# A change to a kernel

A Trainium2 kernel in Tile. Each change is traced through the code before it is run; then its result is given, and at the end why.

## The inputs

From the reference program:

~~~python
D_MODEL = 1024
BATCH = 1
SEQ = 256
DEPTH = 4
N_MIXERS = 3
EPS = 1e-6
N_POOL_LAYERS = (DEPTH + 2) // 3
N_GDN_LAYERS = (DEPTH + 1) // 3
N_MLA_LAYERS = DEPTH // 3
POOL_WIDTH = 2 * D_MODEL
POOL_WINDOWS = (2, 4, 8, 16)
POOL_GROUP = POOL_WIDTH // len(POOL_WINDOWS)
GDN_HEADS = 8
GDN_DK = 128
GDN_DV = 256
GDN_CONV = 4
GDN_CHUNK = 64
GDN_QK = GDN_HEADS * GDN_DK
GDN_V = GDN_HEADS * GDN_DV
GDN_CONV_CH = 2 * GDN_QK + GDN_V
GDN_IN = 2 * GDN_QK + 2 * GDN_V + 2 * GDN_HEADS
MLA_HEADS = 16
MLA_NOPE = 128
MLA_ROPE = 64
MLA_V = 128
MLA_Q_LORA = 768
MLA_KV_LORA = 512
MLA_QK = MLA_NOPE + MLA_ROPE
MLA_WIDTH = MLA_HEADS * MLA_V
MLA_IN = MLA_Q_LORA + MLA_KV_LORA + MLA_ROPE + MLA_WIDTH
ROPE_THETA = 10000.0
Q_BLOCK = 128
kernel_name = "hybrid_pool_gdn_mla_trunk"
_drawn_inputs = setup_inputs
def setup_inputs(seed: int = 0) -> dict:
    key = jax.random.key(seed)
    ks = jax.random.split(key, 24)
    nrm = lambda k, shape, fan: jax.random.normal(k, shape, jnp.float32) * (fan ** -0.5)
    gain = lambda k, shape: 1.0 + 0.02 * jax.random.normal(k, shape, jnp.float32)
    nA, nB, nC = N_POOL_LAYERS, N_GDN_LAYERS, N_MLA_LAYERS
    x = jax.random.normal(ks[0], (BATCH, SEQ, D_MODEL), jnp.float32)
    positions = jnp.broadcast_to(jnp.arange(SEQ, dtype=jnp.int32)[None, :], (BATCH, SEQ))
    dt = jnp.exp(jax.random.uniform(ks[10], (nB, GDN_HEADS), jnp.float32,
                                    math.log(1e-3), math.log(1e-1)))
    return {
        "x": x,
        "positions": positions,
        "norm_g": gain(ks[1], (DEPTH, D_MODEL)),
        "pool_w_in": nrm(ks[2], (nA, D_MODEL, 2 * POOL_WIDTH), D_MODEL),
        "pool_w_grp": nrm(ks[3], (nA, len(POOL_WINDOWS), POOL_GROUP, POOL_GROUP), POOL_GROUP),
        "pool_scale": gain(ks[4], (nA, POOL_WIDTH)),
        "pool_w_out": nrm(ks[5], (nA, POOL_WIDTH, D_MODEL), POOL_WIDTH),
        "gdn_w_in": nrm(ks[6], (nB, D_MODEL, GDN_IN), D_MODEL),
        "gdn_conv": nrm(ks[7], (nB, GDN_CONV, GDN_CONV_CH), GDN_CONV),
        "gdn_a_log": jnp.log(jax.random.uniform(ks[8], (nB, GDN_HEADS), jnp.float32, 1.0, 16.0)),
        "gdn_dt_bias": dt + jnp.log(-jnp.expm1(-dt)),
        "gdn_norm_g": gain(ks[9], (nB, GDN_DV)),
        "gdn_w_out": nrm(ks[11], (nB, GDN_V, D_MODEL), GDN_V),
        "mla_w_in": nrm(ks[12], (nC, D_MODEL, MLA_IN), D_MODEL),
        "mla_q_norm_g": gain(ks[13], (nC, MLA_Q_LORA)),
        "mla_w_uq": nrm(ks[14], (nC, MLA_Q_LORA, MLA_HEADS * MLA_QK), MLA_Q_LORA),
        "mla_kv_norm_g": gain(ks[15], (nC, MLA_KV_LORA)),
        "mla_w_ukv": nrm(ks[16], (nC, MLA_KV_LORA, MLA_HEADS * (MLA_NOPE + MLA_V)), MLA_KV_LORA),
        "mla_w_out": nrm(ks[17], (nC, MLA_WIDTH, D_MODEL), MLA_WIDTH),
        "final_g": gain(ks[18], (D_MODEL,)),
    }
def setup_inputs(seed=0):
    import zlib
    import numpy as np
    out = dict(_drawn_inputs(seed))
    spreads = {}
    factors = {'pool_scale': 4.094,
     'gdn_norm_g': 5.452,
     'mla_q_norm_g': 8.0,
     'mla_kv_norm_g': 8.0,
     'final_g': 2.912}
    for name, (base, spread) in spreads.items():
        noise = np.random.default_rng([zlib.crc32(name.encode()), seed]).standard_normal(out[name].shape)
        drawn = base * np.exp(spread * noise) if base else spread * noise
        out[name] = __import__('jax').numpy.asarray(drawn.astype(out[name].dtype))
    for name, factor in factors.items():
        out[name] = (out[name] * factor).astype(out[name].dtype)
    return out
~~~

## The kernel

This version passes the check below. Parts that the changes do not touch are left out, as marked.

~~~python
from contextlib import ExitStack
import concourse.bass as bass
import concourse.tile as tile
from concourse import mybir
from concourse._compat import with_exitstack
from concourse.masks import make_identity
F32 = mybir.dt.float32
F32R = mybir.dt.float32r
BF16 = mybir.dt.bfloat16
I32 = mybir.dt.int32
AF = mybir.ActivationFunctionType
ALU = mybir.AluOpType
AX = mybir.AxisListType
P = 128
D = 1024
S = 256
NT = S // P
KD = D // P
CW = 512
CUT = 256
KU = 2
EPS = 1e-6
NEG = -1.0e30
POOL_W = 2048
WINDOWS = (2, 4, 8, 16)
GDN_H = 8
GDN_QK = 1024
GDN_V = 2048
MLA_H = 16
ROPE = 64
HALF = 32
NOPE = 128
Q_LORA = 768
KV_LORA = 512
PI_LO = 3.1415925
@with_exitstack
def trunk(ctx: ExitStack, tc: tile.TileContext, x, positions, norm_g, pool_w_in, pool_w_grp,
# ... lines 38 to 41 left out
    PSUM = bass.MemoryType.PSUM
    WARM = (5, 2)
    FREE = 4
    const = ctx.enter_context(tc.tile_pool(name="const", bufs=1))
    s4 = ctx.enter_context(tc.tile_pool(name="s4"))
    rawp = ctx.enter_context(tc.tile_pool(name="rawp", bufs=3))
    ring = ctx.enter_context(tc.tile_pool(name="ring", bufs=9))
    wa = ctx.enter_context(tc.tile_pool(name="wa"))
    wb = ctx.enter_context(tc.tile_pool(name="wb"))
    wh = ctx.enter_context(tc.tile_pool(name="wh"))
    gp = ctx.enter_context(tc.tile_pool(name="gp", bufs=1))
    sm = ctx.enter_context(tc.tile_pool(name="sm", bufs=2))
    acc = ctx.enter_context(tc.tile_pool(name="acc", space=PSUM))
    tps = ctx.enter_context(tc.tile_pool(name="tps", space=PSUM))
    aux = ctx.enter_context(tc.tile_pool(name="aux", space=PSUM))
    dram = ctx.enter_context(tc.tile_pool(name="dram", bufs=1, space=bass.MemoryType.DRAM))
    def big(name, *dims, dt=F32):
        return s4.tile([P, *dims], dt, tag="s4", name=name)
    def worka(name, *dims):
        return wa.tile([P, *dims], F32, tag="wa", name=name)
    def workb(name, *dims):
        return wb.tile([P, *dims], F32, tag="wb", name=name)
    def small(name, *dims, bufs=2):
        return sm.tile([P, *dims], F32, tag=name, name=name, bufs=bufs)
    def bank(pool, name):
        return pool.tile([P, CW], F32, tag=name, name=name)
    def later(*instructions):
        order = ExitStack()
        for ins in instructions:
            order.enter_context(tc.issue_after(ins))
        return order
    mark = {}
    ready = []
    held_back = {"free": 0, "after": []}
    def parted(a, n=P):
        if len(a.shape) == 3 and a.shape[2] != n:
            a = a.rearrange("p h s -> p (h s)")
        if len(a.shape) == 3:
            return a.rearrange("p h (a b) -> p h b a", b=2)
        return a.rearrange("p (g a b) -> p g b a", a=n // 2, b=2)
    def halves(a, n=P):
        if len(a.shape) == 3 and a.shape[2] != n:
            a = a.rearrange("p h s -> p (h s)")
        if len(a.shape) == 3:
            return a.rearrange("p h (b a) -> p h b a", b=2)
        return a.rearrange("p (g b a) -> p g b a", a=n // 2, b=2)
    def inorder(a, n=P):
        if len(a.shape) == 3 and a.shape[2] != n:
            a = a.rearrange("p h s -> p (h s)")
        if len(a.shape) == 3:
            return a.rearrange("p h (a b) -> p h a b", b=2)
        return a.rearrange("p (g a b) -> p g a b", a=n // 2, b=2)
    def woven(a, n=P):
        if len(a.shape) == 3 and a.shape[2] != n:
            a = a.rearrange("p h s -> p (h s)")
        if len(a.shape) == 3:
            return a.rearrange("p h (b a) -> p h a b", b=2)
        return a.rearrange("p (g b a) -> p g a b", a=n // 2, b=2)
    def weights(src, n, cols, raw=None, pool=(), gain=None):
        if raw is None:
            raw = rawp.tile([P, KU * CW], F32, tag="raw", name="raw")
# ... lines 103 to 111 left out
        for k in range(n):
            v = raw[:, k * cols:(k + 1) * cols]
            lo = ring.tile([P, CW], F32R, tag="wlo", name="wlo")[:, :cols]
            hi = ring.tile([P, CW], F32R, tag="whi", name="whi")[:, :cols]
# ... lines 116 to 128 left out
        mark.update(sp=dma.ins, act=a.ins)
# ... lines 130 to 132 left out
    def mm(o, lhs, rhs, start, stop, n=P):
        return nc.tensor.matmul(inorder(o, n), lhsT=lhs, rhs=woven(rhs, n), start=start,
                                stop=stop)
    def unpaired(o, ps, n=CW):
        return halves(o, n), parted(ps, n)
    def mm3(o, lhs, rhs, start, stop):
        mm(o, lhs[0], rhs[0], start, False)
        mm(o, lhs[0], rhs[1], False, False)
        return mm(o, lhs[1], rhs[0], False, stop)
    def project(src, ks, act, cols=CW, chan=False, tail=0, done=None, cuts=1,
                where="acc", pool=(), gain=None, block=None):
        first, last = ks[0][0], sum(ks[-1]) - 1
        def unit(k0, n):
            return weights(src(k0, n), n, cols,
                           pool=[a for a in range(n) if (k0 + a) % KD in pool],
                           gain=None if gain is None else gain[:, k0:k0 + n])
        if chan:
            banks = [bank(acc if where == "acc" else aux, where) for _ in range(2)]
            for k0, n in ks:
                parts = unit(k0, n)
                for j in range(n):
                    k = k0 + j
                    for c in range(cols // P):
                        w = [v[:, c * P:(c + 1) * P] for v in parts[j]]
                        o = banks[c // 2][:, (c % 2) * S:(c % 2 + 1) * S]
                        m = mm3(o, w, act(k, 0, S), k == first and c % 2 == 0,
                                k == last and c % 2 == 1)
            mark["strip"] = m.ins
            return banks
        width = cols // cuts
        banks = [[bank(acc, "acc") for _ in range(cuts)] for _ in range(NT)]
        def rows(t, c, k0, n, parts):
            o, sl = banks[t][c][:, :width], slice(c * width, (c + 1) * width)
            for x, y in ((0, 0), (0, 1), (1, 0)) if n == 1 else ((0, None), (1, 0)):
                for j in range(n):
                    k = k0 + j
                    for z in (0, 1) if y is None else (y,):
                        mm(o, act(k, t * P, P)[x], parts[j][z][:, sl],
                           k == first and x == z == 0, k == last and x == 1, block or width)
        held = []
        for u, (k0, n) in enumerate(ks):
            held.append((k0, n, ready.pop(0) if ready else unit(k0, n)))
            if u < len(ks) - tail:
                now, held = held, []
            elif u == len(ks) - 1:
                now = held
            else:
                continue
            for t in range(NT):
                for c in range(cuts):
                    for one in now:
                        rows(t, c, *one)
                    if done and u == len(ks) - 1:
                        done(t, c, banks[t][c][:, :width])
        return [b[0] for b in banks]
    def units(n):
        return [(k, KU) for k in range(0, n, KU)]
# ... lines 190 to 206 left out
    def sumsq(src, n, o, scale=1.0):
        junk = wh.tile([P, CW + 1], F32, tag="junk", name="junk", bufs=1)
        nc.scalar.activation(junk[:, :n], src, AF.Square, scale=scale, accum_out=o)
    class Split:
        def __init__(self, name, nk):
            self.name, self.nk, self.parts = name, nk, {}
        def part(self, b):
            if b not in self.parts:
                n = min(4, self.nk - 4 * b)
                if n == 4:
                    self.parts[b] = tuple(big(f"{self.name}{x}{b}", 4, S, dt=F32R) for x in "hl")
                else:
                    both = big(f"{self.name}{b}", 2, n, S, dt=F32R)
                    self.parts[b] = (both[:, 0], both[:, 1])
            return self.parts[b]
        def __call__(self, k, a, n):
            return tuple(v[:, k % 4, a:a + n] for v in self.part(k // 4))
        def many(self, k, nk, a, n):
            return tuple(v[:, k % 4:k % 4 + nk, a:a + n] for v in self.part(k // 4))
    xs = [const.tile([P, D + 1], F32, name=f"x{t}") for t in range(NT)]
# ... lines 227 to 242 left out
    def by_row(a, t):
        return a[0, t * P:(t + 1) * P, :].rearrange("(a b) c -> b a c", b=2)
    def load_x(t, c):
        sl = slice(c * CW, (c + 1) * CW)
        for b, queue in enumerate((nc.sync, nc.scalar if c == 0 else nc.sync)):
            queue.dma_start(out=xs[t][b * 64:(b + 1) * 64, sl], in_=by_row(x, t)[b, :, sl])
# ... lines 249 to 252 left out
    ones = const.tile([P, P], F32, name="ones")
    nc.vector.memset(ones, 1.0)
    neghalf = const.tile([P, 2], F32, name="neghalf")
    nc.gpsimd.memset(neghalf, -0.5)
    half = const.tile([P, 1], F32, name="half")
    nc.gpsimd.memset(half, 0.5)
    ident = const.tile([P, P], F32, name="ident")
# ... lines 260 to 262 left out
    def warming(n):
        ps = bank(tps, "tp")
        for _ in range(n):
            nc.tensor.matmul(ps[:, :P], lhsT=ones, rhs=ones, start=True, stop=True)
    warming(WARM[0])
    def gain_tile(row, between):
        g = gp.tile([P, D], F32, tag="gain", name="gain")
        for c in range(2):
            sl = slice(c * CW, (c + 1) * CW)
            nc.sync.dma_start(out=g[:, sl], in_=row[:, sl].to_broadcast([P, CW]))
            if c == 0 and between:
                between()
        return g
    class First:
        def __init__(self):
            self.hT = Split("hT", KD)
            self.gain = const.tile([P, KD], F32, name="gain0")
            self.rT = const.tile([P, S], F32, name="rT")
            self.rP = const.tile([P, 2, S], F32, name="rP")
            self.r = [const.tile([P, 1], F32, name=f"r{t}") for t in range(NT)]
        def columns(self):
            ps = bank(tps, "tp")
            nc.tensor.transpose(ps[:, :KD], grow, ident[:KD, :KD])
            nc.vector.tensor_copy(self.gain, ps[:, :KD])
        def feed(self, t, c):
            ps = bank(tps, "tp")
            for b in range(4):
                a = c * CW + b * P
                nc.tensor.transpose(ps[:, b * P:(b + 1) * P], xs[t][:, a:a + P], ident)
            return split_out((ps.rearrange("p (b s) -> p b s", b=4),
                              self.hT.many(4 * c, 4, t * P, P), None))
        def scales(self):
            ps = bank(aux, "aux")
            for t in range(NT):
                nc.gpsimd.tensor_tensor(out=self.r[t], in0=ms[t], in1=neghalf[:, :1], op=ALU.pow)
                d = workb("diag", P)
                nc.vector.tensor_scalar(d, ident, self.r[t], None, ALU.mult)
                tt = slice(t * P, (t + 1) * P)
                mm(ps[:, tt], ones, d, True, True)
                nc.tensor.matmul(ps[:, S:][:, tt], lhsT=ones, rhs=d, start=True, stop=True)
            nc.vector.tensor_copy(self.rT, ps[:, :S])
            nc.vector.tensor_copy(self.rP, ps[:, None, S:].to_broadcast([P, 2, S]))
    class Normed:
        def __init__(self, row, between=None):
            self.g, self.early = gain_tile(row, between), {}
        def begin(self, t, a):
            sl = slice(a, a + CUT)
            self.early[t, a] = wh.tile([P, CUT], F32, tag="hg", name="hg")
            nc.gpsimd.tensor_tensor(out=self.early[t, a], in0=xs[t][:, sl], in1=self.g[:, sl],
                                    op=ALU.mult)
        def rest(self, t):
# ... lines 314 to 317 left out
            for a in range(0, D, CW):
                h = wh.tile([P, CW], F32, tag="h", name="h")
# ... lines 320 to 330 left out
        def __init__(self, i, between=None):
            super().__init__(norm_g[i:i + 1, :], between)
            self.hT = Split("hT", KD)
        def feed(self, t):
            for c, h in enumerate(self.rest(t)):
                ps = bank(tps, "tp")
                for b in range(4):
                    nc.tensor.transpose(ps[:, b * P:(b + 1) * P], h[:, b * P:(b + 1) * P], ident)
                ins = split_out((ps.rearrange("p (b s) -> p b s", b=4),
                                 self.hT.many(4 * c, 4, t * P, P), None))
                if t == c == 0:
                    held_back["after"] = ins
            if t == 0:
                held_back.update(free=FREE, after=ins)
    def cols_of(w, c0, cols=CW):
        v = w.rearrange("(k p) c -> p k c", p=P)
        return lambda k0, n: v[:, k0:k0 + n, c0:c0 + cols]
    def heads_of(w, e, h0, nh, e0, ne):
        v = w.rearrange("(k p) (h e) -> p k h e", p=P, e=e)
        return lambda k0, n: v[:, k0:k0 + n, h0:h0 + nh, e0:e0 + ne]
    class Final(Normed):
        def __init__(self):
            super().__init__(final_g.rearrange("(a d) -> a d", a=1))
        def feed(self, t):
            y = self.rest(t) if final else [xs[t][:, :CW], xs[t][:, CW:D]]
            for c in range(2):
                sl = slice(c * CW, (c + 1) * CW)
                for b, queue in enumerate((nc.sync, nc.scalar if t else nc.sync)):
                    queue.dma_start(out=by_row(out, t)[b, :, sl], in_=y[c][b * 64:(b + 1) * 64])
    def layer_out(w, yT, ks, i, gain=None):
        def done(t, a, ps):
            n = ps.shape[1]
            xv, pv = unpaired(xs[t][:, a:a + n], ps, n)
            nc.vector.tensor_tensor(out=xv, in0=pv, in1=xv, op=ALU.add)
            part_done(t, a, n)
# ... lines 366 to 370 left out
        def last(t, c, ps):
            done(t, CW + c * CUT, ps)
            if c == 0:
                with later(mark.pop("sofar")):
                    nxt.begin(t, CW)
            else:
                nxt.feed(t)
# ... lines 378 to 380 left out
    colsT = const.tile([P, P], F32, name="colsT")
# ... lines 382 to 397 left out
    def col(name, i):
        return colsT[:, place[name] + i:place[name] + i + 1]
    corr = []
    def window_counts():
        cnt = workb("cnt", 16)
        cnti = const.tile([P, 16], I32, name="cnti")
        nc.gpsimd.iota(cnti, pattern=[[1, 16]], base=1, channel_multiplier=0)
        nc.vector.tensor_copy(cnt, cnti)
        nc.vector.reciprocal(cnt, cnt)
        for g, w in enumerate(WINDOWS):
            cg = const.tile([P, 16], F32, name=f"corr{g}")
            nc.vector.tensor_scalar(cg, cnt, float(w), None, ALU.mult)
            corr.append(cg)
    def pool_layer(i, j, hT):
# ... lines 412 to 414 left out
        order = (3, 2, 1, 0)
        def gate(g):
            chan = g != order[0]
            ks = LEAD if lead and not chan else units(KD)
            banks = project(cols_of(pool_w_in[j], POOL_W + g * CW), ks, hT, chan=chan, gain=gain)
            gs = [worka("gs", CW) for _ in range(NT)]
            if lead and not chan:
                lead.scales()
            for t in range(NT):
                if lead and chan:
                    o, v = unpaired(gs[t], banks[t], P)
                    nc.vector.tensor_tensor(out=o, in0=v, op=ALU.mult,
                                            in1=halves(lead.rP.rearrange("p c s -> p (c s)")))
                    nc.scalar.activation(gs[t], gs[t], AF.Silu)
                else:
                    o, v = unpaired(gs[t], banks[t], P if chan else CW)
                    nc.scalar.activation(o, v, AF.Silu, scale=lead.r[t] if lead else 1.0)
            return gs
# ... lines 433 to 462 left out
        def mixed(g, pT, gs):
# ... lines 464 to 473 left out
            for t in range(NT):
                o, v = unpaired(y[t], banks[t])
                nc.vector.tensor_tensor(out=o, in0=v, in1=halves(gs[t], CW), op=ALU.mult)
            for a in range(2):
                ps = bank(tps, "tp")
# ... lines 479 to 485 left out
        waiting = None
        for g in order:
            gs = gate(g)
            if not place:
                with later(*[m for k, m in mark.items() if k not in ("rest", "strip", "conv", "silu")]):
                    turn_params()
                    window_counts()
            elif setups:
                with later(*[m for k, m in mark.items() if k not in ("rest", "strip", "conv", "silu")]):
                    setups.pop(0)()
            pT = pooled(g)
# ... lines 497 to 500 left out
        at = place[f"pool{j}"]
        return layer_out(pool_w_out[j], yT, [(4 * g + b, KU) for g in order for b in (0, 2)],
                         i, colsT[:, at:at + POOL_W // P])
    GC = {}
    def gdn_setup():
        w_in = gdn_w_in[0]
        utri = const.tile([P, P], F32, name="utri")
        nc.gpsimd.memset(utri, 1.0)
        nc.gpsimd.affine_select(out=utri, in_=utri, compare_op=ALU.is_ge, fill=0.0, base=0,
                                pattern=[[1, P]], channel_multiplier=-1)
        maskT = const.tile([P, P], F32, name="maskT")
        nc.gpsimd.memset(maskT, 0.0)
        nc.gpsimd.affine_select(out=maskT, in_=maskT, compare_op=ALU.is_ge, fill=NEG, base=0,
                                pattern=[[1, 2], [2, P // 2]], channel_multiplier=-1)
        m32 = const.tile([P, 2, 32], F32, name="m32")
        nc.gpsimd.memset(m32, 0.0)
        for a in range(2):
            nc.gpsimd.memset(m32[64 * a + 32:64 * a + 64, a], 1.0)
        half = const.tile([P, NT, GDN_H // 2], F32, name="halves")
        nc.gpsimd.memset(half, -0.5)
        cols = workb("cols", 2, 32)
        for a in range(2):
            nc.gpsimd.memset(cols[:, a, :16], 1.0 - a)
            nc.gpsimd.memset(cols[:, a, 16:], float(a))
        which = const.tile([P, 2, 32], F32, name="which")
        nc.vector.transpose(which.rearrange("p a c -> p (a c)"), cols.rearrange("p a c -> p (a c)"))
        crow = workb("crow", P)
        nc.scalar.dma_start(out=crow, in_=gdn_conv[0].rearrange("k (n p) -> (k n) p", p=P))
        tap = const.tile([P, P], F32, name="tap")
# ... lines 530 to 533 left out
        bws = const.tile([P, KD, 2, 16], F32R, name="bws")
# ... lines 535 to 539 left out
        alog = const.tile([P, GDN_H], F32, name="alog")
        nc.scalar.dma_start(out=alog, in_=gdn_a_log[0:1, :].to_broadcast([P, GDN_H]))
        dtb = const.tile([P, GDN_H], F32, name="dtb")
        nc.scalar.dma_start(out=dtb, in_=gdn_dt_bias[0:1, :].to_broadcast([P, GDN_H]))
        GC.update(utri=utri, maskT=maskT, m32=m32, half=half, which=which, tap=tap, bws=bws,
                  alog=alog, dtb=dtb)
    def gdn_layer(i, j, hT):
        H = GDN_H
        M = NT * H
        DV = 256
        w_in = gdn_w_in[j]
        utri, maskT, m32, half, which, tap, bws, alog, dtb = (
            GC[n] for n in ("utri", "maskT", "m32", "half", "which", "tap", "bws", "alog", "dtb"))
        def sc(name):
            return small(name, NT, H, bufs=1)
        def flat(a):
            return a.rearrange("p t h -> p (t h)")
        gs = []
        def gate(vi):
            banks = project(cols_of(w_in, 2 * GDN_QK + GDN_V + vi * CW), units(KD), hT,
                            pool=((0, 4), (), (3, 7), (3, 7))[vi])
            gs.append(big("gsg", NT, CW))
            for t in range(NT):
                gated = nc.scalar.activation(*unpaired(gs[vi][:, t, :], banks[t]), AF.Silu)
            mark["gate"] = gated.ins
        order = "g0 k0 d a0 k1 a1 s g1 q0 v0 v1 v2 b q1 i V3 c3 g2 u0 u1 g3".split()
        while order[0][0] == "g":
            gate(int(order.pop(0)[1]))
        ps = bank(aux, "aux")
        for k in range(KD):
            for x, part in enumerate(hT(k, 0, S)):
                mm(ps[:32, :S], bws[:, k].rearrange("p a c -> p (a c)"), part,
                   k + x == 0, k == KD - 1 and x == 1)
        ba = workb("ba", S)[:32]
        nc.vector.tensor_copy(ba, ps[:32, :S])
# ... lines 575 to 580 left out
        bt = small("bt", NT, 16, bufs=1)
        nc.vector.tensor_tensor(out=bt, in0=bt2[:, :, 0, :], in1=bt2[:, :, 1, :], op=ALU.add)
        z, az, e1, sp, lga, beta = (sc(n) for n in ("z", "az", "e1", "sp", "lga", "beta"))
        nc.vector.tensor_tensor(out=z, in0=bt[:, :, H:], op=ALU.add,
                                in1=dtb[:, None, :].to_broadcast([P, NT, H]))
        nc.vector.tensor_scalar(az, z, -1.0, None, ALU.mult)
        nc.vector.tensor_tensor(out=az, in0=az, in1=z, op=ALU.max)
        nc.scalar.activation(e1, az, AF.Exp, scale=-1.0)
        nc.scalar.activation(beta, bt[:, :, :H], AF.Exp, scale=-1.0)
        nc.scalar.activation(alog, alog, AF.Exp)
        nc.vector.tensor_scalar(e1, e1, 1.0, None, ALU.add)
        nc.scalar.activation(e1, e1, AF.Ln)
        nc.vector.tensor_scalar(beta, beta, 1.0, None, ALU.add)
        nc.vector.reciprocal(beta, beta)
        nc.vector.tensor_scalar(sp, z, 0.0, None, ALU.max)
        nc.vector.tensor_tensor(out=sp, in0=sp, in1=e1, op=ALU.add)
        nc.vector.tensor_scalar(sp, sp, -1.0, None, ALU.mult)
        nc.vector.tensor_tensor(out=lga, in0=sp, op=ALU.mult,
                                in1=alog[:, None, :].to_broadcast([P, NT, H]))
        ps = bank(aux, "aux")
        nc.tensor.matmul(ps[:, :M], lhsT=utri, rhs=flat(lga), start=True, stop=True)
        G, eG = sc("G"), sc("eG")
        nc.vector.tensor_copy(flat(G), ps[:, :M])
        Gf = flat(G)
# ... lines 605 to 609 left out
        d_g = dram.tile([M, P], F32, name="d_g")
# ... lines 611 to 617 left out
        DT = [big("DT", H, P) for _ in range(NT)]
        Eb = Gb[1]
        def decays():
            with later(mark["conv"], mark["silu"]):
                for t in range(NT):
                    for h in range(H):
                        nc.vector.scalar_tensor_tensor(out=DT[t][:, h, :], in0=Gb[t][:, h, :],
                                                       scalar=G[:, t, h:h + 1], in1=maskT,
                                                       op0=ALU.subtract, op1=ALU.min)
                for a in (*DT, Eb):
                    nc.scalar.activation(a, a, AF.Exp)
        def conv(*tiles):
            def tp(n, c):
                return tap[:, n * 32 + c:n * 32 + c + 1]
            for ps, c, o in tiles:
                nc.scalar.activation(o, ps, AF.Copy, scale=tp(3, c))
            for ps, c, o in tiles:
                for d in range(1, 4):
                    mark["conv"] = nc.vector.scalar_tensor_tensor(
                        out=o[:, d:], in0=ps[:, :S - d], scalar=tp(3 - d, c), in1=o[:, d:],
                        op0=ALU.mult, op1=ALU.add).ins
        Q, B = 4, 32
        C = B // 2
        U = [big("U", H, P) for _ in range(NT)]
# ... lines 642 to 649 left out
        LX = X1[0].rearrange("p m c -> p (m c)")
        Lg = LX[:, :M * B].rearrange("p (m c) -> p m c", m=M)
        Ts = big("T", NT, H, P)
        T = [Ts[:, t] for t in range(NT)]
        for t in range(NT):
            nc.gpsimd.memset(T[t], 0.0)
        kT, qT = [], []
        ktok = big("ktok", H, P)
        ssq = small("ssq", 2, NT, H, bufs=1)
        rk, rki, rq, rq2, s1, s2 = (
            sc(n) for n in ("rk", "rki", "rq", "rq2", "s1", "s2"))
        neG = small("neG", H, bufs=1)
        def power(o, a):
            nc.gpsimd.tensor_tensor(out=o, in0=a, in1=half, op=ALU.pow)
        def channels(dst, c0, hf, which):
            banks = project(cols_of(w_in, c0 + hf * CW), units(KD), hT, chan=True,
                            pool=() if which else (0, 4))
            dst.append(big("kqT", 4, S))
            for b in range(2):
                cv = [worka("cv", S) for _ in range(2)]
                conv(*[(banks[b][:, c * S:(c + 1) * S], (c0 + hf * CW) // P + 2 * b + c, cv[c])
                       for c in range(2)])
                for c in range(2):
                    o, v = dst[hf][:, 2 * b + c, :], cv[c]
                    if which:
                        o, v = halves(o), parted(v)
                    mark["silu"] = nc.scalar.activation(o, v, AF.Silu).ins
            for c in range(0, 4, 2):
                ps = bank(tps, "tp").rearrange("p (t a s) -> p t a s", a=2, t=NT)
                h = 4 * hf + c
                for a in range(2):
                    for t in range(NT):
                        nc.tensor.transpose(ps[:, t, a, :], dst[hf][:, c + a, t * P:(t + 1) * P],
                                            ident)
                sq = worka("sq", NT, 2, P)
                nc.scalar.activation(sq, ps, AF.Square)
                nc.vector.tensor_reduce(ssq[:, which, :, h:h + 2], sq, axis=AX.X, op=ALU.add)
                if which == 0:
                    nc.scalar.copy(ktok[:, h:h + 2, :], ps[:, 0])
        def against(dst, rhs, sf, hf, t):
            ps = bank(aux, "aux").rearrange("p (b s) -> p b s", b=4)
            tt = slice(t * P, (t + 1) * P)
            for b in range(4):
                nc.tensor.matmul(ps[:, b], lhsT=kT[hf][:, b, tt], rhs=rhs[hf][:, b, tt],
                                 start=True, stop=True)
            if sf is None:
                hs = slice(4 * hf, 4 * hf + 4)
                nc.vector.tensor_tensor(out=dst[t][:, hs, :], in0=ps, in1=DT[t][:, hs, :],
                                        op=ALU.mult)
                return
            for b in range(4):
                h = 4 * hf + b
                nc.vector.scalar_tensor_tensor(
                    out=inorder(dst[t][:, h, :]), in0=inorder(ps[:, b]), scalar=sf[:, t, h:h + 1],
                    in1=woven(DT[t][:, h, :]), op0=ALU.mult, op1=ALU.mult)
        LT = [big("LT", H, P) for _ in range(NT)]
        def keys(hf):
            hs = slice(4 * hf, 4 * hf + 4)
            channels(kT, GDN_QK, hf, 0)
            nc.gpsimd.tensor_scalar(ssq[:, 0, :, hs], ssq[:, 0, :, hs], EPS, None, ALU.add)
            power(rk[:, :, hs], ssq[:, 0, :, hs])
            nc.vector.tensor_tensor(out=s1[:, :, hs], in0=rk[:, :, hs], in1=beta[:, :, hs],
                                    op=ALU.mult)
            nc.vector.tensor_tensor(out=s2[:, :, hs], in0=s1[:, :, hs], in1=rk[:, :, hs],
                                    op=ALU.mult)
        def lower(hf):
            for t in range(NT):
                against(LT, kT, s2, hf, t)
                hs = slice(4 * hf, 4 * hf + 4)
                for d in range(Q):
                    dd = slice(d * B, (d + 1) * B)
                    o = Lg[dd, t * H + 4 * hf:t * H + 4 * hf + 4]
                    if t:
                        nc.scalar.copy(o, LT[t][dd, hs, dd])
                    else:
                        nc.gpsimd.tensor_copy(o, LT[t][dd, hs, dd])
        def substitution():
            nc.vector.transpose(Lb, Lg.rearrange("p m c -> p c m")[:, :, None, :].to_broadcast(
                [P, B, 2, M]))
            pr = LX[:, M * B:]
            for r in range(B - 1):
                n, c = B - 1 - r, r // 2 + 1
                pv = pr[:, :n * c].rearrange("m (a b) -> m a b", a=n)
                nc.gpsimd.tensor_tensor(out=pv, op=ALU.mult,
                                        in0=Lb[:, r + 1:, r:r + 1].to_broadcast([P, n, c]),
                                        in1=Tb[:, r:r + 1, :c].to_broadcast([P, n, c]))
                tv = Tb[:, r + 1:, :c]
                mark["blocks"] = nc.gpsimd.tensor_tensor(out=tv, in0=tv, in1=pv,
                                                         op=ALU.subtract).ins
            nc.vector.reciprocal(rki, rk)
            nc.vector.tensor_scalar(neG, eG[:, 1, :], -1.0, None, ALU.mult)
        def blocks_back():
            nc.vector.transpose(turned_.rearrange("p r c -> p (r c)"),
                                Tb.rearrange("p r c -> p c r"))
            tv = turned_.rearrange("p r c -> p (r c)").rearrange("p (c m) -> p m c", m=M)
            for d in range(Q):
                dd = slice(d * B, (d + 1) * B)
                o = Ts[dd, :, :, dd].rearrange("p t h c -> p (t h) c")
                if d % 2:
                    nc.scalar.copy(o, tv[dd])
                else:
                    nc.gpsimd.tensor_copy(o, tv[dd])
            with later(mark["blocks"]):
                nc.gpsimd.tensor_tensor(out=ktok, in0=ktok, op=ALU.mult,
                                        in1=DT[0][:, :, P - 1:].to_broadcast([P, H, P]))
        at_ = []
        def queries(hf):
            if hf == 0:
                at_.extend(big("attnT", H, P) for _ in range(NT))
            channels(qT, 0, hf, 1)
            for t in range(NT):
                against(at_, qT, None, hf, t)
            ev = Eb[:, 4 * hf:4 * hf + 4, :]
            rh, qh = rq[:, :, 4 * hf:4 * hf + 4], rq2[:, :, 4 * hf:4 * hf + 4]
            nc.vector.tensor_tensor(out=ev, in0=ev, in1=qT[hf][:, :, P:], op=ALU.mult)
            with later(mark["blocks"]):
                nc.gpsimd.tensor_scalar(qh, ssq[:, 1, :, 4 * hf:4 * hf + 4], float(P), EPS * P,
                                        ALU.mult, ALU.add)
                power(rh, qh)
                nc.gpsimd.tensor_tensor(out=qh, in0=rh, in1=rh, op=ALU.mult)
                nc.gpsimd.tensor_scalar(qh, qh, 1.0 / DV, None, ALU.mult)
        vR = []
        vbanks = {}
        def values_in(vi):
            vbanks[vi] = project(cols_of(w_in, 2 * GDN_QK + vi * CW), units(KD), hT, chan=True,
                            pool=())
        def values_done(vi):
            banks = vbanks.pop(vi)
            vR.append(big("vR", NT, CW))
            for b in range(2):
# ... lines 780 to 789 left out
                for t in range(NT):
                    nc.scalar.activation(vR[vi][:, t, b * DV:(b + 1) * DV], ps[:, t], AF.Copy,
                                         scale=rki[:, t, h:h + 1])
        def values(vi):
            values_in(vi)
            values_done(vi)
        u1 = []
        def inverses():
            X1.append(big("X1", H, P))
            for t in range(NT):
                nc.gpsimd.memset(X1[t][:, :, 32:64], 0.0)
                nc.vector.transpose(U[t].rearrange("p m c -> p (m c)"),
                                    T[t].rearrange("p m c -> p (m c)"))
            def blocks(a, x):
                return a.rearrange("p m (a b c) -> p m a b c", a=2, b=2)[:, :, :, x]
            def pairs(t):
                ps = bank(aux, "aux").rearrange("p (m a c) -> p m a c", m=H, a=2)
                for h in range(H):
                    nc.tensor.matmul(ps[:, h], lhsT=LT[t][:, h], rhs=blocks(T[t], 0)[:, h],
                                     start=True, stop=True)
                nc.vector.tensor_tensor(out=blocks(X1[t], 0), in0=ps, op=ALU.mult,
                                        in1=m32[:, None].to_broadcast([P, H, 2, 32]))
                ps = bank(aux, "aux").rearrange("p (m a c) -> p m a c", m=H, a=2)
                for h in range(H):
                    nc.tensor.matmul(ps[:96, h], lhsT=X1[t][:, h, :96], rhs=blocks(U[t], 1)[:, h],
                                     start=True, stop=True)
                u = blocks(U[t], 1)[:96]
                nc.vector.tensor_tensor(out=u, in0=u, in1=ps[:96], op=ALU.subtract)
            def whole(t):
# ... lines 819 to 826 left out
                X = workb("X", H, 64)
# ... lines 828 to 834 left out
            for stage in (pairs, whole):
                for t in range(NT):
                    stage(t)
        def news(hf):
            h0 = 4 * hf
            u1.append(big("u1", 4, DV))
            for b in range(2):
                ps = bank(aux, "aux").rearrange("p (b s) -> p b s", b=2)
                for c in range(2):
                    h = h0 + 2 * b + c
                    nc.tensor.matmul(ps[:, c], lhsT=U[0][:, h, :],
                                     rhs=vR[h // 2][:, 0, c * DV:(c + 1) * DV],
                                     start=True, stop=True)
                for c in range(2):
                    h = h0 + 2 * b + c
                    nc.scalar.activation(u1[hf][:, 2 * b + c, :], ps[:, c], AF.Copy,
                                         scale=s2[:, 0, h:h + 1])
        steps = {"g": gate, "k": keys, "a": lower, "q": queries, "v": values, "u": news, "V": values_in,
                 "c": values_done}
        once = {"s": substitution, "d": decays, "b": blocks_back, "i": inverses}
        for name in order:
            if name in "bi":
                with later(mark["strip"], mark["dve" if name == "i" else "conv"]):
                    once[name]()
            elif name in once:
                once[name]()
            else:
                steps[name[0]](int(name[1]))
        yT = Split("yT", POOL_W // P)
        st, vn, v2 = {}, {}, {}
        def state(h):
            ps = bank(aux, "aux")
            nc.tensor.matmul(ps[:, :DV], lhsT=ktok[:, h, :], rhs=u1[h // 4][:, h % 4, :],
                             start=True, stop=True)
            st[h] = workb("st", DV)
            nc.vector.tensor_copy(st[h], ps[:, :DV])
        def unseen(h):
            ps = bank(aux, "aux")
            hv = slice(h % 2 * DV, (h % 2 + 1) * DV)
            nc.tensor.matmul(ps[:, :DV], lhsT=kT[h // 4][:, h % 4, P:], rhs=st[h],
                             start=True, stop=True)
            vn[h] = workb("vn", DV)
            nc.vector.scalar_tensor_tensor(out=vn[h], in0=ps[:, :DV], scalar=neG[:, h:h + 1],
                                           in1=vR[h // 2][:, 1, hv], op0=ALU.mult, op1=ALU.add)
        def second(h):
            ps = bank(aux, "aux")
            nc.tensor.matmul(ps[:, :DV], lhsT=U[1][:, h, :], rhs=vn.pop(h), start=True, stop=True)
            v2[h] = worka("v2", DV)
            nc.scalar.activation(v2[h], ps[:, :DV], AF.Copy, scale=s2[:, 1, h:h + 1])
        def output(h):
            po = bank(aux, "aux").rearrange("p (t s) -> p t s", t=NT)
            nc.tensor.matmul(po[:, 0], lhsT=at_[0][:, h, :], rhs=u1[h // 4][:, h % 4, :],
                             start=True, stop=True)
            nc.tensor.matmul(po[:, 1], lhsT=Eb[:, h, :], rhs=st[h], start=True, stop=False)
            nc.tensor.matmul(po[:, 1], lhsT=at_[1][:, h, :], rhs=v2[h], start=False, stop=True)
            ss = small("oss", NT)
            for t in range(NT):
                sumsq(po[:, t], DV, ss[:, t:t + 1])
            r = small("or", NT)
            nc.gpsimd.tensor_tensor(out=ss, in0=ss, in1=rq2[:, :, h], op=ALU.mult)
            nc.gpsimd.tensor_scalar(ss, ss, EPS, None, ALU.add)
            nc.gpsimd.tensor_tensor(out=r, in0=ss, in1=neghalf, op=ALU.pow)
            nc.gpsimd.tensor_tensor(out=r, in0=r, in1=rq[:, :, h], op=ALU.mult)
            y = worka("yg", NT * DV)
# ... lines 899 to 903 left out
        def turned(h, y):
            ps = bank(tps, "tp")
            for c in range(2):
                for t in range(NT):
                    nc.tensor.transpose(ps[:, c * S + t * P:c * S + (t + 1) * P],
                                        y[:, t * DV + c * P:t * DV + (c + 1) * P], ident)
            split_out(*[(ps[:, c * S:(c + 1) * S], yT(2 * h + c, 0, S), col(f"gdn{j}", c))
                        for c in range(2)])
        ys = {}
        def finished(h):
            turned(h, ys.pop(h))
        def outputs(h):
            ys[h] = output(h)
# ... lines 917 to 922 left out
    def rope_tables():
# ... lines 924 to 926 left out
        posi = const.tile([P, NT], I32, name="posi")
# ... lines 928 to 930 left out
        cs = const.tile([P, NT, 2, HALF], F32, name="cs")
        sn = const.tile([P, NT, 2, HALF], F32, name="sn")
# ... lines 933 to 937 left out
        TP = 6.283185307179586
# ... lines 939 to 941 left out
        MAGIC = 12582912.0
# ... lines 943 to 960 left out
    MC = {}
    def mla_setup():
        MC["rope"] = rope_tables()
        cmask = small("cmask", P, bufs=1)
        nc.gpsimd.memset(cmask, 0.0)
        nc.gpsimd.affine_select(out=cmask, in_=cmask, compare_op=ALU.is_ge, fill=NEG, base=0,
                                pattern=[[-1, P]], channel_multiplier=1)
        for name, src in (("mask16", cmask), ("turn16", ident)):
            MC[name] = const.tile([P, P], BF16, name=name)
            o = MC[name]
            if src is ident:
                o, src = halves(o), parted(src)
            nc.gpsimd.tensor_copy(o, src)
    def mla_layer(i, j, hT):
        w_in = mla_w_in[j]
        H = MLA_H
        SCALE = float(NOPE + ROPE) ** -0.5
        GATE = Q_LORA + KV_LORA + ROPE
        NQ, NKV = Q_LORA // P, KV_LORA // P
# ... lines 980 to 987 left out
        def rotate(ps, t, nh, o):
            def shaped(a):
                return a.rearrange("p (h a b) -> p h a b", h=nh, a=2)
            pv = ps.rearrange("p (h b a) -> p h a b", h=nh, a=2)
            a = shaped(worka("ra", CW)[:, :nh * ROPE])
            b = shaped(worka("rb", CW)[:, :nh * ROPE])
            nc.vector.tensor_tensor(out=a, in0=pv, op=ALU.mult,
                                    in1=cs[:, t, None].to_broadcast([P, nh, 2, HALF]))
            for x in range(2):
                nc.vector.tensor_tensor(out=b[:, :, x, :], in0=pv[:, :, 1 - x, :], op=ALU.mult,
                                        in1=sn[:, t, None, x, :].to_broadcast([P, nh, HALF]))
            nc.gpsimd.tensor_tensor(out=shaped(o), in0=a, in1=b, op=ALU.add)
# ... lines 1000 to 1011 left out
        krs = tuple(sm.tile([P, 2, S], F32R, tag="krs" + x, name="krs" + x, bufs=1) for x in "hl")
# ... lines 1013 to 1032 left out
        def gate(vi):
            banks = project(cols_of(w_in, GATE + vi * CW), units(KD), hT, chan=True)
            gs.append(big("gsm", 4, S))
            for b in range(2):
                nc.scalar.activation(*unpaired(gs[vi][:, 2 * b:2 * b + 2, :],
                                               banks[b].rearrange("p (c s) -> p c s", c=2), P),
                                     AF.Silu)
# ... lines 1040 to 1111 left out
            def masked(t):
                nc.tensor.matmul(ps[:, 2 * t * P:(2 * t + 1) * P], lhsT=turn16, rhs=mask16,
                                 start=False, stop=True)
# ... lines 1115 to 1134 left out
        def flipped(h):
            sb = probs.pop(h)
            ps = bank(tps, "tp")
            for a in range(3):
                nc.tensor.transpose(ps[:, a * P:(a + 1) * P], sb[:, a * P:(a + 1) * P], ident)
            pTs[h] = (tuple(wa.tile([P, S], F32R, tag="pT" + x, name="pT" + x) for x in "hl"),
                      worka("pT1", P))
            nc.scalar.copy(pTs[h][1], ps[:, S:3 * P])
            split_out((ps[:, :S], pTs[h][0], None))
        def weighted(h):
            pT, pT1 = pTs.pop(h)
            po = bank(aux, "aux")[:, :S]
            (vs, v1), vh = v[h // 4], slice(h % 4 * P, (h % 4 + 1) * P)
            mm3(po, [a[:, vh] for a in vs], pT, True, False)
            mm(po[:, P:], v1[:, vh], pT1, False, True)
            y = worka("ym", S)
            nc.vector.tensor_tensor(out=halves(y), in0=parted(po), in1=halves(gs[h // 4][:, h % 4, :]),
                                    op=ALU.mult)
            split_out((y, yT(h, 0, S), None))
# ... lines 1154 to 1166 left out
    LEAD = [(0, 1), (1, 1), (2, 1), (3, 1), (4, 2), (6, 2)]
    def prefetch(u):
        k, n = LEAD[u]
        ready.append(weights(first(k, n), n, CW, worka("raw", CW) if n == 1 else None,
                             gain=nxt.gain[:, k:k + n]))
# ... lines 1172 to 1197 left out
_INS = ["x", "positions", "norm_g", "pool_w_in", "pool_w_grp", "pool_scale", "pool_w_out",
# ... lines 1199 to 1201 left out
def build(inputs, **opts):
# ... lines 1203 to 1206 left out
    for name in _INS:
        a = np.ascontiguousarray(inputs[name])
        arrays[f"in_{name}_dram"] = a
        args.append(nc.dram_tensor(f"in_{name}_dram", a.shape, mybir.dt.from_np(a.dtype),
                                   kind="ExternalInput").ap())
    args.append(nc.dram_tensor("out_0_dram", inputs["x"].shape, F32, kind="ExternalOutput").ap())
# ... lines 1213 to 1215 left out
def kernel(**inputs):
    from concourse.bass_utils import run_bass_kernel_spmd
    nc, arrays = build(inputs)
    r = run_bass_kernel_spmd(nc, [arrays], core_ids=[0])
    return r.results[0]["out_0_dram"]
~~~

## The check

Each version is built for the chip and then run in the instruction-level simulator with its race detector on. The run must end, and the outputs must be finite and agree with the reference within bounds. A version can fail by a data race, a semaphore race, a deadlock, NaN or inf, wrong values, a read of memory that it has not written, or a refusal by the build. The simulator fills memory that was never written with NaN and refuses most reads of bytes that still belong to an earlier tile. Tile gives a tile its slot at its first write; tiles of one tag take their slots in the order in which the code first writes them, while other ready work may be reordered; a deadlock over slots is found when the kernel is built. The race detector takes semaphore waits and drains, with what follows from them, as order. Queue order serves between TensorE's matmuls and transposes, except in the row-tile case below; on another engine it does not order a compute instruction's write after an earlier compute instruction's read, whatever the distance. It also counts as data races, when nothing orders them, two engines on one PSUM bank and 32-partition quadrant, reads included; two matmuls from different row tiles of one tiling mode into one bank and quadrant; and two Pool instructions in which different Q7 cores both read or both write the same 16 partitions, the cores being counted from each operand's start partition. A wait on an engine's compute instruction covers its earlier compute instructions. Most reads of SBUF or PSUM bytes last written under another tensor's name are refused, padding included.

## Change 1, to the kernel above

~~~diff
--- before.py
+++ after.py
@@ -562,7 +562,7 @@
             for t in range(NT):
                 gated = nc.scalar.activation(*unpaired(gs[vi][:, t, :], banks[t]), AF.Silu)
             mark["gate"] = gated.ins
-        order = "g0 k0 d a0 k1 a1 s g1 q0 v0 v1 v2 b q1 i V3 c3 g2 u0 u1 g3".split()
+        order = "g0 k0 d a0 g1 k1 a1 s q0 v0 v1 i v2 q1 V3 c3 g2 u0 u1 g3".split()
         while order[0][0] == "g":
             gate(int(order.pop(0)[1]))
         ps = bank(aux, "aux")
@@ -748,10 +748,7 @@
                 if d % 2:
                     nc.scalar.copy(o, tv[dd])
                 else:
-                    nc.gpsimd.tensor_copy(o, tv[dd])
-            with later(mark["blocks"]):
-                nc.gpsimd.tensor_tensor(out=ktok, in0=ktok, op=ALU.mult,
-                                        in1=DT[0][:, :, P - 1:].to_broadcast([P, H, P]))
+                    mark["back"] = nc.gpsimd.tensor_copy(o, tv[dd]).ins
         at_ = []
         def queries(hf):
             if hf == 0:
@@ -760,14 +757,15 @@
             for t in range(NT):
                 against(at_, qT, None, hf, t)
             ev = Eb[:, 4 * hf:4 * hf + 4, :]
-            rh, qh = rq[:, :, 4 * hf:4 * hf + 4], rq2[:, :, 4 * hf:4 * hf + 4]
             nc.vector.tensor_tensor(out=ev, in0=ev, in1=qT[hf][:, :, P:], op=ALU.mult)
-            with later(mark["blocks"]):
-                nc.gpsimd.tensor_scalar(qh, ssq[:, 1, :, 4 * hf:4 * hf + 4], float(P), EPS * P,
-                                        ALU.mult, ALU.add)
-                power(rh, qh)
-                nc.gpsimd.tensor_tensor(out=qh, in0=rh, in1=rh, op=ALU.mult)
-                nc.gpsimd.tensor_scalar(qh, qh, 1.0 / DV, None, ALU.mult)
+        def query_norms():
+            with later(mark["back"]):
+                nc.gpsimd.tensor_scalar(rq2, ssq[:, 1], float(P), EPS * P, ALU.mult, ALU.add)
+                power(rq, rq2)
+                nc.gpsimd.tensor_tensor(out=rq2, in0=rq, in1=rq, op=ALU.mult)
+                nc.gpsimd.tensor_scalar(rq2, rq2, 1.0 / DV, None, ALU.mult)
+                nc.gpsimd.tensor_tensor(out=ktok, in0=ktok, op=ALU.mult,
+                                        in1=DT[0][:, :, P - 1:].to_broadcast([P, H, P]))
         vR = []
         vbanks = {}
         def values_in(vi):
@@ -851,7 +849,8 @@
                                          scale=s2[:, 0, h:h + 1])
         steps = {"g": gate, "k": keys, "a": lower, "q": queries, "v": values, "u": news, "V": values_in,
                  "c": values_done}
-        once = {"s": substitution, "d": decays, "b": blocks_back, "i": inverses}
+        once = {"s": substitution, "d": decays, "b": blocks_back, "i": inverses,
+                "n": query_norms}
         for name in order:
             if name in "bi":
                 with later(mark["strip"], mark["dve" if name == "i" else "conv"]):
~~~

### Trace

1. The diff, hunk by hunk.
 - Hunk 1 replaces the `order` string. The tokens are now g0 k0 d a0 g1 k1 a1 s q0 v0 v1 i v2 q1 V3 c3 g2 u0 u1 g3. This alters the first-write order of tag `s4` tiles (`gsg`, `kqT`, `vR`, `attnT`, `X1`, `u1`).
 - Hunk 2, in `blocks_back`: the Pool copies into `Ts` now record `mark["back"]`. The `ktok` scaling by `DT[0]` leaves this function.
 - Hunk 3, in `queries`: the four Pool operations on `rq` and `rq2` for one half of the heads leave. A new function `query_norms` does them over all heads and holds the `ktok` scaling.
 - Hunk 4 adds `"n": query_norms` to `once`.

2. The token loop, by hand. `while order[0][0] == "g"` pops g0, and k0 stops it. The remaining 19 tokens then go through `for name in order`.
 - First trips: k0 goes to `steps["k"](0)`, then `d` is in `once`, so `decays()` runs.
 - Middle trips: `s` calls `substitution()`. Then come q0, v0, v1. `i` is in `"bi"`, so `inverses()` runs under `later(mark["strip"], mark["dve"])`.
 - Last trips: u0, u1, g3.
 All 20 new tokens against the 21 old ones: old had `b` between v2 and q1; new has no `b`. The new string also has no `n`. Is either function reached by another route?

3. Routes to `query_norms`. The name appears in its definition and in `once`. `once[name]()` is called only with a name from the order string, and `n` is not among its 20 tokens. Left-out lines cannot call it: the diff adds the name, and the lines outside the hunks are unchanged. So `query_norms` never runs.

4. Routes to `blocks_back`. It appears under key `b` only, and the string has none. The printed part of `inverses` begins with `X1.append(big("X1", H, P))`, the memsets and the transposes of `T[t]`, with no call to it. Parts of `whole` and `values_done` are left out, but the previous version ran it from the order, so nothing printed suggests a second call. On the printed lines it does not run.

5. Who writes `rq` and `rq2` now? They are made by `sc(n)`, that is `small(name, NT, H, bufs=1)`, in pool `sm`, each its own tag, [128, 2, 8] float32.
 - Before, `queries(0)` wrote heads 0 to 3 and `queries(1)` heads 4 to 7: `tensor_scalar(qh, ...)`, `power(rh, qh)`, the square, the `1.0 / DV` scaling. Hunk 3 deletes these.
 - Now the only printed writes are `nc.gpsimd.tensor_scalar(rq2, ssq[:, 1], ...)`, `power(rq, rq2)` and the two after, all inside `query_norms`.
 By step 3 none of these is emitted, so neither tile has a write.

6. Who reads them? `output(h)`: `nc.gpsimd.tensor_tensor(out=ss, in0=ss, in1=rq2[:, :, h], op=ALU.mult)` and later `nc.gpsimd.tensor_tensor(out=r, in0=r, in1=rq[:, :, h], op=ALU.mult)`. `outputs(h)` calls `output(h)` for the heads; the loop that calls it lies in left-out lines, but it is the path that produces `yg` and then `yT` through `turned`. For h = 0 the read takes columns 0 and 8 of each partition's 16 floats in `rq2`; for h = 7 columns 7 and 15. None of them was ever written. A tile takes its slot at its first write, so this tile has no slot of its own; were it placed, its bytes would be NaN from the fill or those of an earlier tile. The failure is certain on every schedule.

7. Effects of the missing `blocks_back`. `nc.gpsimd.memset(T[t], 0.0)` does write `Ts`, so `inverses` reads zeros rather than unwritten bytes: `nc.vector.transpose(U[t]..., T[t]...)` copies zeros into `U`. In `pairs`, `rhs=blocks(T[t], 0)[:, h]` is zero, so `X1` gets zero in those blocks, and `U` keeps zero. The 32 by 32 inverse blocks that `substitution` left in `Tb` never reach `Ts`. Unless the left-out lines of `whole` supply them, the products in `news` are built from a zero inverse. That gives finite wrong values, a second fault that needs a completed run to show.

8. `ktok`. Its scaling by the last column of `DT[0]` sits only in `query_norms`, so `state(h)` would use unscaled keys. `ktok` itself is written by `nc.scalar.copy(ktok[:, h:h + 2, :], ps[:, 0])` in k0 and k1 for h = 0, 2, 4, 6, so the bytes are written; only the values are wrong.

9. Missing marks. Does `mark["back"]` raise a KeyError? It would be looked up only inside `query_norms`, which is not called. `mark["blocks"]` is still set in `substitution`, and nothing printed now reads it. `mark["strip"]` is set by any `chan` projection before `i`. `mark["dve"]` is assigned in left-out lines; `weights` and `split_out` have run many times by then, but the assignment itself is not visible. No fault is shown.

10. Slots of `s4`. `gsg` for g1 is now first written before `kqT` of k1, and `X1` before the third `vR` (v2). The pool's size is not in the printed lines, so the total cannot be formed. The other consumers stay behind their producers: `vR` needs `rki`, computed in `s`; u0 and u1 come after `i` and need `vR[0]` to `vR[3]`, with c3 before u0. No waiting cycle appears from the printed lines, but a deadlock over slots cannot be excluded.

11. Operand legality of the new code. `query_norms` uses SBUF operands on Pool only, which matches the Trainium skill's rule on PSUM that GpSimd cannot touch it. This is moot, since it is not emitted.

12. Weighing. The never-written `rq` and `rq2` are certain and are met when the first output head is emitted or run. Wrong values from a zero inverse and unscaled `ktok` would come later, at the comparison. A slot deadlock is only possible. If the builder itself rejects a tile without a write, the cause remains this read. The forecast is a read of memory never written, in `output(0)` on `rq2`.

Verdict before the run: it reads memory that it has not written, or goes out of bounds (chance of passing: 2 in 100).

### Result

The version read memory that it had not written, or went out of bounds.

~~~text
RuntimeError: Attempt to read data for sbuf tensor rq2_2503 (id: 471) accessed memory that's uninitialized
~~~

## Trying a fix

Steps 3 and 5 found it: `rq2_2503` is `rq2`, unwritten because `order` lacks `n`. Step 4's missing `b` is the same slip. `b` returns before `i`, and `n` is added after q1. With `n` there, `power(rq, rq2)` would pair 8 heads with a 4-head `half`, so it goes by halves.

~~~diff
--- before.py
+++ after.py
@@ -563,5 +563,5 @@
                 gated = nc.scalar.activation(*unpaired(gs[vi][:, t, :], banks[t]), AF.Silu)
             mark["gate"] = gated.ins
-        order = "g0 k0 d a0 g1 k1 a1 s q0 v0 v1 i v2 q1 V3 c3 g2 u0 u1 g3".split()
+        order = "g0 k0 d a0 g1 k1 a1 s q0 v0 v1 b i v2 q1 n V3 c3 g2 u0 u1 g3".split()
         while order[0][0] == "g":
             gate(int(order.pop(0)[1]))
@@ -762,5 +762,6 @@
             with later(mark["back"]):
                 nc.gpsimd.tensor_scalar(rq2, ssq[:, 1], float(P), EPS * P, ALU.mult, ALU.add)
-                power(rq, rq2)
+                for hs in (slice(0, H // 2), slice(H // 2, H)):
+                    power(rq[:, :, hs], rq2[:, :, hs])
                 nc.gpsimd.tensor_tensor(out=rq2, in0=rq, in1=rq, op=ALU.mult)
                 nc.gpsimd.tensor_scalar(rq2, rq2, 1.0 / DV, None, ALU.mult)
~~~

`b` fills `Ts` before `i` and sets `mark["back"]`; `n` then writes all heads of `rq` and `rq2` and scales `ktok` before the outputs. Each power now matches `half` at 2 by 4. The main risk is slots of `s4`: at `i` both `DT` tiles are still needed by q1, though `vR` of v2 does not exist yet. The size of the pool is not printed, so a deadlock stays possible. Chance of passing: 72 in 100.

The patched version passed the check.

The run confirms that the patched version builds, ends and agrees with the reference, so the slot risk did not come true; it was not run on a chip. The patch cures the fault and keeps the new order and `query_norms`: g1 stays before k1 and `i` before v2. Only `power` goes back to one call for each four heads. No run tested the split `power` alone, so its need rests on the printed shapes. Another mend, not run, is to widen `half` in `gdn_setup`; `power` reads `half` itself, so it would have to take a slice of it for the calls in `keys`.

## Why change 1 failed

The stated check decides: a Pool `tensor_tensor`'s read of memory that no instruction has written is refused. Before the change, q0 and q1 protected the read in `output(h)`, because `queries` itself wrote its four heads of both tiles, in the shape of `half`. A chip would be harmed too: the code leaves the norm factors as whatever the bytes held, and on the printed lines the `Ts` blocks stay zero and `ktok` unscaled.

The trace in hindsight. The forecast was right. Steps 2, 3 and 5 decided it, and step 6 found the read.

Step 6 is false in "this tile has no slot of its own": the message names the tile as an sbuf tensor, so it had been placed.

Step 11 compared memories and not shapes, and so missed the pairing of 8 heads with `half`'s 4.

Step 9 says of `mark["blocks"]` that "nothing printed now reads it". It overlooks the list over `mark.items()` in `pool_layer`, which takes every mark but four and does not leave out `blocks`. Whether `setups` still holds anything after the GDN layer rests on left-out lines. The verdict does not depend on it.

The first result closes step 10's deadlock doubt, because the build ended, and the `mark["dve"]` lookup of step 9. The second faults of steps 7 and 8 are absent from the patched version, which calls `b` and `n`. Step 7 depended on the unseen part of `whole`; its wrong values were not run.

To carry over. When a change moves writes into a new function dispatched by a token string, check that the string contains its token and that tokens already there were not lost. Also check the operand shapes inside the uncalled function.
